# A change to a kernel

A Trainium2 kernel in Tile for eight cores. Each change is traced through the code before it is run; then its result is given, and at the end why.

## The inputs

From the reference program:

~~~python
D_MODEL = 1024
BATCH = 1
SEQ = 256
DEPTH = 2
GRID_W = 64
CTX_LEN = 256
CHUNK = 128
A_GROUP_DIM = 128
A_GROUPS = D_MODEL // A_GROUP_DIM
D_A = A_GROUPS * A_GROUP_DIM
R_HEADS = 4
R_QK_DIM = D_MODEL // 8
R_V_DIM = D_MODEL // 4
D_RQK = R_HEADS * R_QK_DIM
D_RV = R_HEADS * R_V_DIM
D_IN = 2 * D_A + 2 * D_RQK + 2 * D_RV + 2 * D_MODEL
KV_START = 2 * D_A + D_RQK
KV_END = KV_START + D_RQK + D_RV
ROPE_BASE = 10000.0
MOE_GROUPS = 4
EXPERTS_PER_GROUP = 8
N_EXPERTS = MOE_GROUPS * EXPERTS_PER_GROUP
TOP_K = 2
EXPERT_FF = D_MODEL // 2
MOE_BLOCK = 128
EPS = 1e-6
kernel_name = 'hybrid_sgu_retention_hmoe_dit'
_drawn_inputs = setup_float32
def setup_float32(seed: int = 0) -> dict:
    key = jax.random.key(0)
    ks = jax.random.split(key, 24)
    f32 = jnp.float32
    d = D_MODEL
    def nrm(k, shape, s):
        return jax.random.normal(k, shape, f32) * s
    base_logit = jnp.log(2.0 ** (5.0 + jnp.arange(R_HEADS, dtype=f32)) - 1.0)
    return {
        'x': nrm(ks[0], (BATCH, SEQ, d), 1.0),
        'c': nrm(ks[1], (BATCH, d), 1.0),
        'ctx': nrm(ks[2], (BATCH, CTX_LEN, d), 1.0),
        'c_ctx': nrm(ks[3], (d,), 1.0),
        'w_ada': nrm(ks[4], (DEPTH, d, 6 * d), 0.5 * d ** -0.5),
        'b_ada': nrm(ks[5], (DEPTH, 6 * d), 0.02),
        'g_mix': 1.0 + nrm(ks[6], (DEPTH, d), 0.02),
        'g_ffn': 1.0 + nrm(ks[7], (DEPTH, d), 0.02),
        'w_in': nrm(ks[8], (DEPTH, d, D_IN), d ** -0.5),
        'w_s': nrm(ks[9], (DEPTH, A_GROUPS, CHUNK, CHUNK), CHUNK ** -0.5),
        'b_s': 1.0 + nrm(ks[10], (DEPTH, A_GROUPS, CHUNK), 0.02),
        'g_sgu': 1.0 + nrm(ks[11], (DEPTH, D_A), 0.02),
        'decay_logit': base_logit + nrm(ks[12], (DEPTH, 2, R_HEADS), 0.1),
        'w_pa': nrm(ks[13], (DEPTH, D_A, d), D_A ** -0.5),
        'w_pb': nrm(ks[14], (DEPTH, D_RV, d), D_RV ** -0.5),
        'w_out': nrm(ks[15], (DEPTH, d, d), d ** -0.5),
        'w_group': nrm(ks[16], (DEPTH, d, MOE_GROUPS), d ** -0.5),
        'b_group': nrm(ks[17], (DEPTH, MOE_GROUPS), 0.01),
        'w_erouter': nrm(ks[18], (DEPTH, d, N_EXPERTS), d ** -0.5),
        'b_erouter': nrm(ks[19], (DEPTH, N_EXPERTS), 0.01),
        'w1': nrm(ks[20], (DEPTH, N_EXPERTS, d, EXPERT_FF), d ** -0.5),
        'w3': nrm(ks[21], (DEPTH, N_EXPERTS, d, EXPERT_FF), d ** -0.5),
        'w2': nrm(ks[22], (DEPTH, N_EXPERTS, EXPERT_FF, d), EXPERT_FF ** -0.5),
        'g_final': 1.0 + nrm(ks[23], (d,), 0.02),
    }
def setup_float32(seed=0):
    import zlib
    import numpy as np
    out = dict(_drawn_inputs(seed))
    spreads = {}
    factors = {'g_mix': 4.774,
     'g_ffn': 3.173,
     'b_s': 5.356,
     'g_sgu': 8.0,
     'b_group': 8.0,
     'b_erouter': 6.847,
     'g_final': 2.905}
    for name, (base, spread) in spreads.items():
        noise = np.random.default_rng([zlib.crc32(name.encode()), seed]).standard_normal(out[name].shape)
        drawn = base * np.exp(spread * noise) if base else spread * noise
        out[name] = jnp.asarray(drawn.astype(out[name].dtype))
    for name, factor in factors.items():
        out[name] = (out[name] * factor).astype(out[name].dtype)
    return out
def setup_inputs():
    return {k: jnp.asarray(v).astype(jnp.bfloat16) for k, v in setup_float32(0).items()}
~~~

## The kernel

This version passes the check below. Parts that the changes do not touch are left out, as marked.

~~~python
import numpy as np
from concourse import mybir
import concourse.bass as bass
from concourse.kernels.custom_comms import mesh
F32 = mybir.dt.float32
F16 = mybir.dt.float16
BF = mybir.dt.bfloat16
I32 = mybir.dt.int32
AF = mybir.ActivationFunctionType
OP = mybir.AluOpType
AX = mybir.AxisListType
E = mybir.EngineType
G8 = [list(range(8))]
ALL8 = ("core_a", "core_b", "hbm")
Q4 = ("core_a", "core_b")
CAP = 64
EPS = 1e-6
def input_shard_spec():
    return {
        "g_ffn": (None, ALL8), "g_final": (ALL8,),
        "w_s": (None, Q4, None, None), "b_s": (None, Q4, None), "g_sgu": (None, Q4),
        "decay_logit": (None, None, Q4),
        "w_pa": (None, None, ALL8), "w_pb": (None, None, ALL8), "w_out": (None, None, ALL8),
        "w_group": (None, ALL8, None), "w_erouter": (None, ALL8, None),
        "w1": (None, ALL8, None, None), "w3": (None, ALL8, None, None), "w2": (None, ALL8, None, None),
    }
def _tables():
    inv = (10000.0 ** (-np.arange(32, dtype=np.float32) / 32)).astype(np.float32)
    n = np.arange(256)
    ang = np.concatenate([(n // 64).astype(np.float32)[:, None] * inv, (n % 64).astype(np.float32)[:, None] * inv], 1)
    rot = np.stack([np.repeat(np.cos(ang), 2, 1).T, np.repeat(np.sin(ang), 2, 1).T], 1).astype(np.float32)
    ex = np.zeros((2, 128, 4, 2, 128), np.float32)
    for j in range(2):
        i = j * 128 + np.arange(128)[None, :]
        for ch in range(2):
            m = ch * 128 + np.arange(128)[:, None]
            ex[j, :, 2 * ch, 0] = np.maximum(i - m, 0)
            ex[j, :, 2 * ch, 1] = np.maximum(m - i, 0)
            ex[j, :, 2 * ch + 1, 0] = 256 + i - m
            ex[j, :, 2 * ch + 1, 1] = 256 - i + m
    eye = np.eye(128, dtype=np.float32)
    sw = np.zeros((128, 128), np.float32)
    a = np.arange(0, 128, 2)
    sw[a + 1, a] = -1.0
    sw[a, a + 1] = 1.0
    tri = np.triu(np.ones((128, 128), np.float32), 1)
    c16 = np.stack([eye, sw, tri, np.ones((128, 128), np.float32)], 1).astype(np.float16)
    return dict(rot=rot.astype(np.float16), ex=ex.astype(np.float16), c16=c16, eye=eye)
def kernel(tc, ins, outs):
    with tc.manual_schedule(engines={E.PE, E.Activation, E.DVE}):
        _kernel(tc, ins, outs)
def _kernel(tc, ins, outs):
    nc = tc.nc
    V, S, P, T = nc.vector, nc.scalar, nc.gpsimd, nc.tensor
    pid = nc.partition_id()
    hv = pid // 2
    jv = pid % 2
    tabs = {k: nc.inline_tensor(v, name="tab_" + k) for k, v in _tables().items()}
    wq = []
    def after(i, first):
        tc.add_manual_dep(i.ins, first.ins.name, mybir.DependencyInfo(mybir.DependencyClass.Sync, mybir.DependencyReason.DATA), reason="order")
    pace = [4]
    def wdma(out, in_, behind=None):
        ahead = pace[0]
        i = nc.sync.dma_start(out=out, in_=in_)
        if behind is not None:
            after(i, behind)
        if len(wq) >= ahead:
            after(i, wq[-ahead])
        wq.append(i)
        return i
    turn = [0]
    def stream(aux):
        if aux:
            return "aux"
        turn[0] = (turn[0] + 1) % 4
        return "s%d" % turn[0]
    def gather8(dst, src, pat="R p f -> S p R f", aux=False):
        mesh.tile_mesh_allgather_device(tc, dst, src, pat, replica_groups=G8, stream=stream(aux))
    cp = tc.sbuf_pool(name="consts", bufs=1)
# ... lines 81 to 85 left out
    with cp as cp, wp as wp, ep as ep, ap_ as ac, xp as xp, pp as pp:
        def psum(dt=F32):
            return pp.tile([128, 512 if dt == F32 else 1024], dt, name="ps" if dt == F32 else "psh", tag="ps")
        def rsqrt_pool(a):
            V.tensor_scalar(out=a, in0=a, scalar1=EPS, scalar2=None, op0=OP.add)
            P.tensor_tensor(out=a, in0=a, in1=mhalf[:, :a.shape[-1]], op=OP.pow)
        def rsqrt_act(a):
            S.activation(a, a, AF.Sqrt, scale=1.0 / 1024, bias=epst[:, 0:1])
            V.reciprocal(a, a)
        def warm(src, k):
            pw = psum()
            w = src.shape[-1]
            for i in range(k):
                T.matmul(pw[:, :w], lhsT=src[:, 0:128], rhs=src, start=True, stop=True)
        rows = lambda ap: ap.rearrange("(a p) -> a p", p=128)
        vecA = cp.tile([16, 128], BF, name="vecA")
        S.dma_start(out=vecA[0:8, :], in_=rows(ins["c"][0]))
        S.dma_start(out=vecA[8:16, :], in_=rows(ins["c_ctx"][:]))
        dlb = cp.tile([128, 4], BF, name="dlb")
        S.dma_start(out=dlb[:], in_=ins["decay_logit"][:].rearrange("l d o -> (l d o)").partition_broadcast(128))
        wad0 = ac.tile([128, 8, 256], BF, name="wad0", tag="t4b")
        adv = ins["w_ada"].rearrange("l (k p) c -> l p k c", p=128)
        xin = xp.tile([128, 2, 2, 1024], BF, name="xin", tag="x8")
# ... lines 109 to 114 left out
        NB = 14
        vecB = cp.tile([NB, 128], BF, name="vecB")
        c16 = cp.tile([128, 4, 128], F16, name="c16")
        P.dma_start(out=c16[:], in_=tabs["c16"][:])
        vecD = cp.tile([32, 128], BF, name="vecD")
        P.dma_start(out=vecD[0:16, :], in_=rows(ins["b_ada"][0, 0:2048]))
        P.dma_start(out=vecD[16:24, :], in_=rows(ins["g_mix"][0]))
        P.dma_start(out=vecD[24:32, :], in_=rows(ins["b_ada"][1, 0:1024]))
        for l in range(2):
            P.dma_start(out=vecB[6 * l:6 * l + 6, :], in_=ins["b_ada"][l].rearrange("(s d p) -> s d p", d=8, p=128)[:, bass.ds(pid, 1), :].rearrange("s o p -> (s o) p"))
        P.dma_start(out=vecB[12:14, :], in_=ins["g_mix"][:, bass.ds(pid * 128, 128)])
        ident, swp, tri, ones16 = (c16[:, i, :] for i in range(4))
        vecC = cp.tile([7, 128], BF, name="vecC")
        def load_win(l, names, behind=None):
            win = ins["w_in"][l].rearrange("(k p) c -> p k c", p=128)
            w = {}
            for nm in names:
                if nm in ("w_pa", "w_pb", "w_out"):
                    width, src = 128, ins[nm][l].rearrange("(k p) c -> p k c", p=128)
                else:
                    off, width, idx = {"u": (0, 256, hv), "va": (1024, 256, hv), "q": (2048, 128, hv), "k": (2560, 128, hv), "v": (3072, 256, hv),
                                       "gr": (4096, 256, hv), "ga": (5120, 128, pid), "gb": (6144, 128, pid)}[nm]
                    src = win[:, :, bass.ds(idx * width + off, width)]
                t = wp.tile([128, 8, width], BF, name="w_" + nm, tag="w_" + nm)
                for q in range(2):
                    wdma(t[:, 4 * q:4 * q + 4, :], src[:, 4 * q:4 * q + 4, :], behind=behind)
                w[nm] = t
            return w
        w1a = ep.tile([128, 4, 8, 512], BF, name="w1a")
        w3a = ep.tile([128, 4, 8, 512], BF, name="w3a")
        w2a = ep.tile([128, 4, 4, 1024], BF, name="w2a")
        def load_expert(l, e):
            for t, nm in ((w1a, "w1"), (w3a, "w3")):
                src = ins[nm][l, e].rearrange("(k p) c -> p k c", p=128)
                for q in range(4):
                    wdma(t[:, e, 2 * q:2 * q + 2, :], src[:, 2 * q:2 * q + 2, :])
            src = ins["w2"][l, e].rearrange("(k p) c -> p k c", p=128)
            for q in range(4):
                wdma(w2a[:, e, q:q + 1, :], src[:, q:q + 1, :])
        NAMES1 = ("k", "q", "va", "v", "u", "gr", "ga", "gb")
        NAMES2 = ("w_pa", "w_pb", "w_out")
        eye32 = cp.tile([128, 128], F32, name="eye32")
        ext = ac.tile([128, 4, 2, 128], F16, name="ext", tag="cw")
        rot = cp.tile([128, 2, 256], F16, name="rot")
        rotq = cp.tile([128, 2, 128], F16, name="rotq")
        wsb = ac.tile([128, 4, 128], BF, name="wsb", tag="on")
        bsb = cp.tile([128, 4, 128], BF, name="bsb")
        brb = cp.tile([128, 2, 36], BF, name="brb")
        wrb = cp.tile([128, 2, 36], BF, name="wrb")
        wts = load_win(0, NAMES1[:2])
        wdma(rot[:], tabs["rot"][:])
        wdma(ext[:], tabs["ex"][bass.ds(jv, 1)].rearrange("a p k d n -> p (a k) d n"))
        wts.update(load_win(0, NAMES1[2:4]))
        def load_tables():
            wdma(wsb[:], ins["w_s"][:].rearrange("l g (a i) q -> (l g a) i q", i=4))
            wdma(bsb[:], ins["b_s"][:].rearrange("l b p -> (l b) p").partition_broadcast(128))
            after(P.dma_start(out=vecC[0:2, :], in_=ins["g_ffn"][:]), marks[-1])
            after(P.dma_start(out=vecC[2:6, :], in_=ins["g_sgu"].rearrange("l (b p) -> (l b) p", p=128)), marks[-1])
            after(P.dma_start(out=vecC[6:7, :], in_=ins["g_final"].rearrange("(o p) -> o p", o=1)), marks[-1])
            after(P.dma_start(out=eye32[:], in_=tabs["eye"][:]), marks[-1])
            after(P.dma_start(out=brb[:, :, 0:4], in_=ins["b_group"][:].partition_broadcast(128)), marks[-1])
            after(P.dma_start(out=brb[:, :, 4:36], in_=ins["b_erouter"][:].partition_broadcast(128)), marks[-1])
            after(P.dma_start(out=wrb[:, :, 0:4], in_=ins["w_group"].rearrange("l p e -> p l e")), marks[-1])
            after(P.dma_start(out=wrb[:, :, 4:36], in_=ins["w_erouter"].rearrange("l p e -> p l e")), marks[-1])
        ones32 = cp.tile([128, 128], F32, name="ones32")
        V.memset(ones32[:], 1.0)
        iot = cp.tile([128, CAP], F16, name="iot")
        P.iota(iot[:], pattern=[[1, CAP]], base=0, channel_multiplier=0, allow_small_or_imprecise_dtypes=True)
        mhalf = cp.tile([128, 4], F32, name="mhalf")
        V.memset(mhalf[:], -0.5)
        epst = cp.tile([128, 1], F32, name="epst")
        V.memset(epst[:], EPS)
        onesb = cp.tile([128, 1], BF, name="onesb")
        V.memset(onesb[:], 1.0)
        identb = cp.tile([128, 128], BF, name="identb")
        V.tensor_copy(identb[:], ident)
        pv = psum(BF)
        T.transpose(pv[:, 0:16], vecA[:], identb[:16, :16])
        vA = cp.tile([128, 16], F32, name="vA")
        V.tensor_copy(vA[:], pv[:, 0:16])
        cs = cp.tile([128, 2, 8], F16, name="cs")
        th = cp.tile([128, 16], F32, name="th")
        tiny0 = cp.tile([128, 1], F32, name="tiny0")
        xs = cp.tile([128, 2, 2], F32, name="xs")
        junk = [ac.tile([128, 1024], F16, name="junk", tag=tg) for tg in ("t4a", "t2c")]
        def square(ty):
            S.activation(junk[0][:], xin[:, ty, 0], AF.Square, accum_out=xs[:, ty, 0:1])
            V.tensor_tensor_reduce(out=junk[1][:], in0=xin[:, ty, 1], in1=xin[:, ty, 1], scale=1.0, scalar=0.0, op0=OP.mult, op1=OP.add, accum_out=xs[:, ty, 1:2])
        def rstd(ty):
            V.tensor_scalar(out=xs[:, ty], in0=xs[:, ty], scalar1=1.0 / 1024, scalar2=None, op0=OP.mult)
            rsqrt_pool(xs[:, ty])
        def norm(ty):
            V.tensor_scalar(out=xn[:, ty, 0], in0=xin[:, ty, 0], scalar1=xs[:, ty, 0:1], scalar2=None, op0=OP.mult)
            V.tensor_scalar(out=xn[:, ty, 1], in0=xin[:, ty, 1], scalar1=xs[:, ty, 1:2], scalar2=None, op0=OP.mult)
        def transp(ty):
            for kh in range(2):
                px = psum(F16)
                for k in range(4):
                    for j in range(2):
                        T.transpose(px[:, (2 * k + j) * 128:(2 * k + j + 1) * 128], xn[:, ty, j, (4 * kh + k) * 128:(4 * kh + k + 1) * 128], ident)
                pxs.append(px)
        marks = []
        def modulate(ty):
            for k in (0, 4, 1, 5, 2, 6, 3, 7):
                src = pxs[2 * ty + k // 4][:, k % 4 * 256:k % 4 * 256 + 256]
                if k >= 4:
                    S.activation(hT[:, ty, k, :], src, AF.Identity, scale=A1f[:, k, ty:ty + 1], bias=shf[:, k, ty:ty + 1])
                else:
                    i = V.tensor_scalar(out=hT[:, ty, k, :], in0=src, scalar1=A1f[:, k, ty:ty + 1], scalar2=shf[:, k, ty:ty + 1], op0=OP.mult, op1=OP.add)
                    marks.append(i)
        own = [cp.tile([128, 6, 2], F32, name=f"own{l}") for l in range(2)]
        A1 = cp.tile([128, 2], F32, name="A1")
        vc = cp.tile([128, 24], F32, name="vc")
        vd = cp.tile([128, 32], F32, name="vd")
        xn = xp.tile([128, 2, 2, 1024], F16, name="xn", tag="x8")
        hT = xp.tile([128, 2, 8, 256], F16, name="hT", tag="x8")
# ... lines 231 to 238 left out
        dec = cp.tile([128, 2, 4, 128], F16, name="dec")
        dl = cp.tile([128, 4], F32, name="dl")
        t4 = cp.tile([128, 4], F32, name="t4")
# ... lines 242 to 246 left out
        mine0 = cp.tile([128, 4], F32, name="mine0a")
        V.tensor_copy(mine0[:], pm[:, 0:4])
        mf = cp.tile([128, 8, 4], F32, name="mods0a")
# ... lines 250 to 262 left out
        shf = cp.tile([128, 8, 2], F32, name="shf")
        A1f = cp.tile([128, 8, 2], F32, name="A1f")
# ... lines 265 to 273 left out
        xT = cp.tile([128, 2, 2, 128], F32, name="xT")
        pxx = psum(BF)
        xobs = []
        def own_block():
            xob = ac.tile([128, 2, 2, 128], BF, name="xob", tag="mT")
            V.tensor_copy(xob[:].rearrange("p t j k -> p (t j) k"), xin[:].rearrange("p t j d -> p (t j) d")[:, :, bass.ds(pid * 128, 128)])
            return xob
        def own_x(xob):
            for t in range(4):
                T.transpose(pxx[:, t * 128:(t + 1) * 128], xob[:, t // 2, t % 2, :], identb[:])
            V.tensor_copy(xT[:].rearrange("p t j k -> p (t j k)"), pxx[:, :512])
        dtmp = {}
        def decay_a(l):
            ta = ac.tile([128, 4, 2, 128], F32, name="ta", tag="t4b")
            for d in range(2):
                V.tensor_scalar(out=ta[:, :, d, :], in0=ext[:, :, d, :], scalar1=dl[:, 2 * l + d:2 * l + d + 1], scalar2=None, op0=OP.mult)
            for ch in range(2):
                V.tensor_add(ta[:, 2 * ch, 0, :], ta[:, 2 * ch, 0, :], ta[:, 2 * ch, 1, :])
            S.activation(ta[:].rearrange("p a b c -> p (a b c)"), ta[:].rearrange("p a b c -> p (a b c)"), AF.Exp)
            dtmp[l] = ta
        def decay_b(l):
            ta = dtmp[l]
            for ch in range(2):
                V.tensor_add(ta[:, 2 * ch + 1, 0, :], ta[:, 2 * ch + 1, 0, :], ta[:, 2 * ch + 1, 1, :])
            V.tensor_scalar(out=dec[:, l], in0=ta[:, :, 0, :], scalar1=128.0 ** -0.5, scalar2=None, op0=OP.mult)
        decay_a(0)
        wsT = cp.tile([128, 4, 128], BF, name="wsT")
        def late_constants():
            pvc = psum(BF)
            T.transpose(pvc[:, 0:7], vecC[:], identb[:7, :7])
            pw = psum(BF)
            for i in range(4):
                T.transpose(pw[:, i * 128:(i + 1) * 128], wsb[:, i, :], identb[:])
            V.tensor_copy(vc[:, 14:21], pvc[:, 0:7])
            V.tensor_copy(wsT[:].rearrange("q g (a i) -> q i g a", i=4), pw[:, :512].rearrange("q (i g a) -> q i g a", i=4, g=4))
        def adaln(l, tiles):
            q = tiles[0].shape[1] // 128
            pm = psum()
            for k in range(8):
                for i in range(q):
                    T.matmul(pm[:, 2 * i:2 * i + 2], lhsT=tiles[k][:, i * 128:(i + 1) * 128], rhs=cs[:, :, k], start=(k == 0 and i == 0), stop=(k == 7), skip_group_check=True)
            mine = cp.tile([128, 12], F32, name=f"mine{l}")
            V.tensor_copy(mine[:, :2 * q], pm[:, :2 * q])
            mods = cp.tile([128, 8, 12], F32, name=f"mods{l}")
            gather8(mods[:].rearrange("p r f -> p (r f)")[:, :16 * q].rearrange("p (r f) -> p r f", r=8), mine[:, :2 * q], aux=True)
            return mods[:].rearrange("p r f -> p (r f)")[:, :16 * q].rearrange("p (s d c) -> p s d c", d=8, c=2)
        lay = [dict(), dict()]
        def own_mods(l, full, s0):
            o = own[l]
            V.tensor_tensor(out=o[:, s0:6], in0=full[:, :, bass.ds(pid, 1), :].rearrange("p s o c -> p (s o) c"),
                            in1=vc[:, 6 * l + s0:6 * l + 6].unsqueeze(2).to_broadcast([128, 6 - s0, 2]), op=OP.add)
            if s0 == 0:
                V.tensor_scalar(out=A1[:], in0=o[:, 1], scalar1=1.0, scalar2=vc[:, 12 + l:13 + l], op0=OP.add, op1=OP.mult)
        def prep_a(l):
            nt = 2 if l == 0 else 1
            o = own[l]
            A2 = cp.tile([128, 2], F32, name=f"A2_{l}")
            V.tensor_scalar(out=A2[:], in0=o[:, 4], scalar1=1.0, scalar2=vc[:, 14 + l:15 + l], op0=OP.add, op1=OP.mult)
            gt1h = cp.tile([128, 2], F32, name=f"gt1h_{l}")
            V.tensor_scalar(out=gt1h[:], in0=o[:, 2], scalar1=0.5, scalar2=None, op0=OP.mult)
            wr = cp.tile([128, 36], F32, name=f"wr_{l}")
            V.tensor_copy(wr[:], wrb[:, l])
            wrA = cp.tile([128, 2, 36], F32, name=f"wrA_{l}")
            B2b = cp.tile([128, 2, 128], F32, name=f"B2b_{l}")
            pcb = psum()
            for ty in range(nt):
                V.tensor_scalar(out=wrA[:, ty], in0=wr[:], scalar1=A2[:, ty:ty + 1], scalar2=None, op0=OP.mult)
                T.matmul(pcb[0:1, ty * 36:ty * 36 + 36], lhsT=o[:, 3, ty:ty + 1], rhs=wr[:], start=True, stop=True)
                dg = ac.tile([128, 128], F32, name="dg", tag="bb", bufs=2)
                V.tensor_scalar(out=dg[:], in0=eye32[:], scalar1=o[:, 3, ty:ty + 1], scalar2=None, op0=OP.mult)
                T.matmul(pcb[:, 128 + ty * 128:256 + ty * 128], lhsT=ones32[:], rhs=dg[:], start=True, stop=True)
            cbs = ac.tile([1, 72], F32, name="cbs", tag="cbs")
            V.tensor_copy(cbs[:, :nt * 36], pcb[0:1, :nt * 36])
            cba = ac.tile([8, 72], F32, name="cba", tag="cba")
# ... lines 348 to 350 left out
        def prep_b(l):
            nt = 2 if l == 0 else 1
            cB = cp.tile([128, 2, 12], F32, name=f"cB_{l}")
            pcs = psum()
            T.matmul(pcs[:, :nt * 36], lhsT=ones32[0:8, :], rhs=lay[l]["cba"][:, :nt * 36], start=True, stop=True)
            for lo, n, src in ((0, 4, slice(0, 4)), (4, 8, bass.ds(hv * 8 + 4, 8))):
                V.tensor_tensor(out=cB[:, :nt, lo:lo + n], in0=pcs[:, :nt * 36].rearrange("p (t e) -> p t e", t=nt)[:, :, src], in1=brb[:, l, src].unsqueeze(1).to_broadcast([128, nt, n]), op=OP.add)
            lay[l]["cB"] = cB
        def layer(l, hT, wts, hook):
            nt = 2 if l == 0 else 1
            n = nt * 128
            M = 2 * n
            NT = 2 * nt
            h_tile = lambda k, j, ty: hT[:, ty, k, j * 128:j * 128 + 128]
            h_all = lambda k: hT[:, :nt, k, :].rearrange("p t (j m) -> p j t m", j=2)
            def x8(nm):
                t = xp.tile([128, 8, 512], F16, name=nm, tag="x8")
                return t[:].rearrange("p r f -> p (r f)")[:, :8 * M].rearrange("p (r f) -> p r f", r=8)
            kT = ac.tile([128, 2, 2, 128], F16, name="kT", tag="kT")
            qT = ac.tile([128, 256], F16, name="qT", tag="qT")
            rt = ac.tile([128, 384], F32, name="rt", tag="t2a")
            rt2 = ac.tile([128, 384], F32, name="rt2", tag="t2b")
            vg = ac.tile([128, 2, 256], F32, name="vg", tag="t2c")
            st = ac.tile([128, 2, 2], F32, name="st", tag="st")
            sqv = ac.tile([128, 256], F32, name="sqv", tag="sqv")
            sta = ac.tile([128, 8, 4], F32, name="sta", tag="sta")
            uT = ac.tile([128, 512], F16, name="uT", tag="uT")
            v16 = ac.tile([128, 4, 256], F16, name="v16", tag="t2d")
            sc = ac.tile([128, 6, 128], F16, name="sc", tag="sc")
            mu = ac.tile([128, 2, 2], F32, name="mu", tag="mu")
            m2 = ac.tile([128, 2], F32, name="m2", tag="m2")
            vn = ac.tile([128, 2, 256], F16, name="vn", tag="vn")
            ho = ac.tile([128, 2, 8, 128], F16, name="ho", tag="t4a") if l == 0 else None
            def gelu_stats(pva):
                for ty in range(nt):
                    S.activation(vg[:, ty], pva[:, ty * 256:ty * 256 + 256], AF.Gelu_apprx_tanh, accum_out=st[:, ty, 0:1])
                for ty in range(nt):
                    S.activation(sqv[:], vg[:, ty], AF.Square, accum_out=st[:, ty, 1:2])
                gather8(sta[:, :, :2 * nt], st[:, :nt].rearrange("p a b -> p (a b)"))
            def rotary_a():
                V.tensor_tensor(out=rt2[:, 0:256].rearrange("p (a b) -> p a b", a=2), in0=kT[:, :, 0, :], in1=rot[:, 0, :].rearrange("p (a b) -> p a b", a=2), op=OP.mult)
                V.tensor_tensor(out=rt2[:, 256:384], in0=qT[:, 0:128], in1=rotq[:, 0, :], op=OP.mult)
            def rotary_b():
                psw = psum()
                T.matmul(psw[:, 0:256], lhsT=swp, rhs=kT[:, :, 0, :], start=True, stop=True)
                T.matmul(psw[:, 256:384], lhsT=swp, rhs=qT[:, 0:128], start=True, stop=True)
                V.tensor_tensor(out=rt[:, 0:256], in0=psw[:, 0:256], in1=rot[:, 1, :], op=OP.mult)
                V.tensor_tensor(out=rt[:, 256:384], in0=psw[:, 256:384], in1=rotq[:, 1, :], op=OP.mult)
                V.tensor_tensor(out=kT[:, :, 0, :], in0=rt[:, 0:256].rearrange("p (a b) -> p a b", a=2), in1=rt2[:, 0:256].rearrange("p (a b) -> p a b", a=2), op=OP.add)
                V.tensor_tensor(out=qT[:, 0:128], in0=rt[:, 256:384], in1=rt2[:, 256:384], op=OP.add)
            def scores():
                psc = psum()
                for t in range(4):
                    T.matmul(psc[:, t * 128:(t + 1) * 128], lhsT=kT[:, t // 2, t % 2, :], rhs=qT[:, 0:128], start=True, stop=True)
                V.tensor_tensor(out=sc[:, 0:4, :].rearrange("p a b -> p (a b)"), in0=psc[:, :512], in1=dec[:, l].rearrange("p a b -> p (a b)"), op=OP.mult)
            def va_stats():
                V.tensor_reduce(out=mu[:, :nt], in_=sta[:, :, :2 * nt].rearrange("p (h j) (t s) -> p j t s h", j=2, s=2)[:, bass.ds(jv, 1)].rearrange("p o t s h -> p (o t) s h"), axis=AX.X, op=OP.add)
                V.tensor_scalar(out=mu[:, :nt], in0=mu[:, :nt], scalar1=1.0 / 1024, scalar2=None, op0=OP.mult)
                V.tensor_tensor(out=m2[:, :nt], in0=mu[:, :nt, 0], in1=mu[:, :nt, 0], op=OP.mult)
                V.tensor_tensor(out=mu[:, :nt, 1], in0=mu[:, :nt, 1], in1=m2[:, :nt], op=OP.subtract)
                V.tensor_scalar(out=mu[:, :nt, 1], in0=mu[:, :nt, 1], scalar1=0.0, scalar2=EPS, op0=OP.max, op1=OP.add)
                P.tensor_tensor(out=mu[:, :nt, 1], in0=mu[:, :nt, 1], in1=mhalf[:, :nt], op=OP.pow)
            def gate_a():
                for ty in range(nt):
                    V.tensor_scalar(out=vn[:, ty], in0=vg[:, ty], scalar1=mu[:, ty, 0:1], scalar2=mu[:, ty, 1:2], op0=OP.subtract, op1=OP.mult)
            def projT(nm):
                p_ = psum()
                for b in range(2):
                    for k in range(8):
                        T.matmul(p_[:, b * n:(b + 1) * n], lhsT=wts[nm][:, k, b * 128:(b + 1) * 128], rhs=ho[:, :nt, k, :], start=(k == 0), stop=(k == 7))
                return p_[:, :M]
            def front0():
                def keys(ty):
                    pk = psum()
                    for k in range(8):
                        T.matmul(pk[:, :256], lhsT=wts["k"][:, k, :], rhs=hT[:, ty, k, :], start=(k == 0), stop=(k == 7))
                    (V.tensor_copy if ty == 0 else S.copy)(kT[:, :, ty, :], pk[:, :256].rearrange("p (j m) -> p j m", j=2))
                def own_tokens(ty):
                    V.tensor_copy(ho[:, ty], hT[:, ty].rearrange("p k (j m) -> p k j m", j=2)[:, :, bass.ds(jv, 1), :].rearrange("p k o m -> p k (o m)"))
                def values(j):
                    pvv = psum()
                    for ty in range(2):
                        for k in range(8):
                            T.matmul(pvv[:, ty * 256:ty * 256 + 256], lhsT=h_tile(k, j, ty), rhs=wts["v"][:, k, :], start=(k == 0), stop=(k == 7))
                    S.copy(v16[:, 2 * j:2 * j + 2, :].rearrange("p a b -> p (a b)"), pvv[:, :512])
# ... lines 436 to 459 left out
            def front1():
                ho1 = ac.tile([128, 8, 130], F16, name="ho1", tag="t4a")
                V.tensor_copy(ho1[:, :, 128:129], d1["sh"][:, :, 0:1])
                V.tensor_copy(ho1[:, :, 0:128], hT[:, 0, :, 0:256].rearrange("p k (j m) -> p k j m", j=2)[:, :, bass.ds(jv, 1), :].rearrange("p k o m -> p k (o m)"))
                def keys(ty):
                    pk = psum()
                    for k in range(8):
                        T.matmul(pk[:, :257], lhsT=wts["k"][:, k, :], rhs=hT[:, ty, k, 0:257], start=(k == 0), stop=(k == 7))
                    return pk
                def keys_out(ty, pk):
                    tk = ac.tile([128, 256], F32, name="tk", tag="ea", bufs=2)
                    V.tensor_tensor(out=tk[:], in0=pk[:, 0:256], in1=rb[:, ty], op=OP.mult)
                    S.copy(kb[:, ty:ty + 1], pk[:, 256:257])
                    S.activation(kT[:, :, ty, :], tk[:].rearrange("p (j m) -> p j m", j=2), AF.Identity, bias=kb[:, ty:ty + 1])
                def values(ty):
                    pvv = psum()
                    for j in range(2):
                        for k in range(8):
                            T.matmul(pvv[:, j * 256:j * 256 + 256], lhsT=hT[:, ty, k, j * 128:j * 128 + 128], rhs=wts["v"][:, k, :], start=(k == 0), stop=(k == 7))
                    return pvv
                def values_out(ty, pvv):
                    for j in range(2):
                        V.scalar_tensor_tensor(out=v16[:, 2 * j + ty, :], in0=pvv[:, j * 256:j * 256 + 256], scalar=rs1[:, 2 * ty + j:2 * ty + j + 1], in1=bt[:, 1 + ty], op0=OP.mult, op1=OP.add)
                kb = ac.tile([128, 8], F32, name="kb", tag="kb")
                rso = ac.tile([128, 1], F32, name="rso", tag="rso")
# ... lines 485 to 493 left out
                vaN = ac.tile([128, 256], F32, name="vaN", tag="ea", bufs=2)
# ... lines 495 to 498 left out
                tq = ac.tile([128, 256], F32, name="tq", tag="ea", bufs=2)
# ... lines 500 to 521 left out
            def proj1(nm, ho1):
                p_ = psum()
                for b in range(2):
                    for k in range(8):
                        T.matmul(p_[:, b * 129:b * 129 + 129], lhsT=wts[nm][:, k, b * 128:(b + 1) * 128], rhs=ho1[:, k, 0:129], start=(k == 0), stop=(k == 7))
                return p_[:, 0:258].rearrange("p (b m) -> p b m", b=2)
            def scaled(p_):
                t_ = ac.tile([128, 2, 128], F32, name="tsc", tag="ea", bufs=2)
                V.tensor_tensor(out=t_[:], in0=p_[:, :, 0:128], in1=rbo[:].unsqueeze(1).to_broadcast([128, 2, 128]), op=OP.mult)
                return t_
# ... lines 532 to 541 left out
            mv = ac.tile([128, 2, 2], F32, name="mv", tag="mv")
            on = ac.tile([128, 2, 256], F16, name="on", tag="on")
            bn = ac.tile([128, 2, 6], F32, name="bn", tag="bn")
            def norm_b():
                for ty in range(nt):
                    V.bn_stats(out=bn[:, ty], in_=po[:, ty * 256:ty * 256 + 256])
                for ty in range(nt):
                    V.bn_aggr(out=mv[:, ty], in_=bn[:, ty])
                rsqrt_pool(mv[:, :nt, 1])
# ... lines 551 to 553 left out
            else:
                ts = scaled(pgr)
                pg = ac.tile([128, 256], F32, name="pgs", tag="sqv")
                gb = ac.tile([128, 2], F32, name="gb", tag="bsc", bufs=2)
# ... lines 558 to 562 left out
            def gating():
                for b in range(2):
                    for ty in range(nt):
                        T.matmul(psg[:, b * n + ty * 128:b * n + ty * 128 + 128], lhsT=vn[:, ty, b * 128:(b + 1) * 128], rhs=wsT[:, 2 * l + b, :], start=True, stop=True)
            gating()
            gr = ac.tile([128, 512], F32, name="gr", tag="t2b")
# ... lines 569 to 573 left out
            sy = ac.tile([128, 512], F32, name="sy", tag="t2a")
# ... lines 575 to 577 left out
            ya = ac.tile([128, 512], F16, name="ya", tag="ya")
# ... lines 579 to 588 left out
            yb = ac.tile([128, 512], F16, name="yb", tag="yb")
# ... lines 590 to 592 left out
            sg = ac.tile([128, 2, 512], F16, name="sg", tag="t2e")
            for ab, nm in ((0, "ga"), (1, "gb")):
# ... lines 595 to 599 left out
                else:
                    for k in range(8):
                        T.matmul(pg_[:, :257], lhsT=wts[nm][:, k, :], rhs=hT[:, 0, k, 0:257], start=(k == 0), stop=(k == 7))
                    tg = ac.tile([128, 256], F32, name="tg", tag="ea", bufs=2)
                    bg = ac.tile([128, 2], F32, name="bg", tag="bsc", bufs=2)
# ... lines 605 to 608 left out
            tm = ac.tile([128, 2, 512], F32, name="tm", tag="t4b")
# ... lines 610 to 617 left out
            mT = ac.tile([128, 512], F16, name="mT", tag="mT")
# ... lines 619 to 630 left out
            sq = ac.tile([128, 2, 2, 128], BF, name="sq", tag="t2a")
# ... lines 632 to 637 left out
            st2 = ac.tile([128, 4 * 37], F32, name="st2", tag="st2")
            V.tensor_copy(st2[:, :NT * 37], pl[:, :NT * 37])
            sa2 = xp.tile([128, 8, 256], F32, name="sa2", tag="x8")
            sa = sa2[:].rearrange("p r f -> p (r f)")[:, :8 * NT * 37].rearrange("p (r f) -> p r f", r=8)
            gather8(sa, st2[:, :NT * 37])
            xA = ac.tile([128, 2, 2, 128], F32, name="xA", tag="t2b")
# ... lines 644 to 648 left out
            tiny = ac.tile([128, 1], F32, name="tiny", tag="tiny")
# ... lines 650 to 653 left out
            rs = ac.tile([128, 4], F32, name="rs", tag="rs")
            V.tensor_reduce(out=rs[:, :NT], in_=sa[:, :, NT * 36:].rearrange("p r f -> p f r"), axis=AX.X, op=OP.add)
            S.activation(rs[:, :NT], rs[:, :NT], AF.Sqrt, scale=1.0 / 1024, bias=epst[:, 0:1])
            lgn = ac.tile([128, NT, 12], F32, name="lgn", tag="lgn")
# ... lines 658 to 661 left out
            h2 = ac.tile([128, 4, 128], F16, name="h2", tag="h2")
# ... lines 663 to 669 left out
            def small(nm, *shape):
                return ac.tile([128, *shape], F32, name="r_" + nm, tag="r_" + nm)
# ... lines 672 to 677 left out
            sl = ac.tile([128, NT, 4], F16, name="r_sl", tag="r_sl")
# ... lines 679 to 687 left out
            pm_ = ac.tile([128, NT, 4], F16, name="r_pm", tag="r_pm")
# ... lines 689 to 692 left out
            oh = ac.tile([128, 4, 4, CAP], F16, name="oh", tag="t2c")
            V.tensor_tensor(out=oh[:, :NT].rearrange("p n e s -> p (n e) s"), in0=iot[:].unsqueeze(1).to_broadcast([128, 4 * NT, CAP]),
                            in1=pm_[:].rearrange("p n e -> p (n e)").unsqueeze(2).to_broadcast([128, 4 * NT, CAP]), op=OP.is_equal)
            ci = ac.tile([1, 12], I32, name="ci", tag="ci")
# ... lines 697 to 728 left out
            ohw = ac.tile([128, 4, 4 * CAP], F16, name="ohw", tag="t2d")
            P.tensor_tensor(out=ohw[:, :NT].rearrange("p n (e s) -> p (n e) s", e=4), in0=oh[:, :NT].rearrange("p n e s -> p (n e) s"),
                            in1=i1[:].rearrange("p n e -> p (n e)").unsqueeze(2).to_broadcast([128, 4 * NT, CAP]), op=OP.mult)
            warm(h2[:, :NT].rearrange("p t f -> p (t f)"), 7)
            xg = ac.tile([128, 8, 4 * CAP], F16, name="xg", tag="t4a")
            for hh in range(4):
                pg_ = psum()
                for b in range(2):
                    for t in range(NT):
                        T.matmul(pg_[:, b * 256:(b + 1) * 256], lhsT=ha[:, 2 * hh + b, t * 128:(t + 1) * 128],
                                 rhs=oh[:, t].rearrange("p e s -> p (e s)"), start=(t == 0), stop=(t == NT - 1))
                (V.tensor_copy if hh % 2 else S.copy)(xg[:, 2 * hh:2 * hh + 2, :].rearrange("p a b -> p (a b)"), pg_[:, :512])
            y16 = ac.tile([128, 2, 1024], F16, name="y16", tag="t4b")
            cw = ac.tile([128, 2, 512], F16, name="cw", tag="cw")
            act = {}
            eng = [E.PE, E.Activation, E.DVE, E.Pool, E.SP]
            more = [nc.values_load(ci[0:1, e:e + 1], engines=eng, min_val=0, max_val=n * 2 // CAP) for e in range(4 if l == 0 else 0)]
            most = nc.values_load(ci[0:1, 4:5], engines=eng, min_val=0, max_val=n * 2)
            one = lambda e: slice(e, e + 1) if isinstance(e, int) else bass.ds(e, 1)
            def expert(t, e):
                return t[:, e] if isinstance(e, int) else t[:, bass.ds(e, 1)].rearrange("p o k f -> p (o k) f")
            def up(e, xe=None):
                w1, w3 = expert(w1a, e), expert(w3a, e)
                x_ = xe
                if xe is None:
                    x_ = xg[:, :, e * CAP:(e + 1) * CAP]
                p1 = psum()
                for wi, w in ((0, w1), (1, w3)):
                    for k in range(8):
                        for fb in range(4):
                            T.matmul(p1[:, wi * 256 + fb * 64:wi * 256 + fb * 64 + 64], lhsT=w[:, k, fb * 128:(fb + 1) * 128], rhs=x_[:, k, :], start=(wi == 0 and k == 0 and fb == 0), stop=(k == 7), skip_group_check=True)
                ta = ac.tile([128, 256], F32, name="ea", tag="ea", bufs=2)
                S.activation(ta[:], p1[:, 0:256], AF.Tanh, scale=0.5)
                V.scalar_tensor_tensor(out=ta[:], in0=ta[:], scalar=1.0, in1=p1[:, 0:256], op0=OP.add, op1=OP.mult)
                at = ac.tile([128, 4, CAP], F16, name="at", tag="at", bufs=4)
                V.scalar_tensor_tensor(out=at[:].rearrange("p a b -> p (a b)"), in0=ta[:], scalar=0.5, in1=p1[:, 256:512], op0=OP.mult, op1=OP.mult)
                if xe is not None:
                    return at
                act[e] = at
            def down(pr):
                py = [psum(), psum()]
                for fb in range(4):
                    for hf in range(2):
                        for o in range(2):
                            T.matmul(py[hf][o * 64:o * 64 + 64, :], lhsT=act[2 * pr + o][:, fb, :], rhs=w2a[:, 2 * pr + o, fb, hf * 512:(hf + 1) * 512], start=(fb == 0), stop=(fb == 3))
                for hf in range(2):
                    (S.copy if hf == 0 else V.tensor_copy)(y16[:, pr, hf * 512:(hf + 1) * 512], py[hf][:])
            up(0)
            hook("expert", 0)
            for pr in range(2):
                pc = psum(F16)
                for t in range(NT):
                    T.transpose(pc[:, t * 128:(t + 1) * 128], ohw[:, t, pr * 128:(pr + 1) * 128], ident)
                S.copy(cw[:, pr, :M], pc[:, :M])
            up(1)
            hook("expert", 1)
            up(2)
            hook("expert", 2)
            up(3)
            hook("expert", 3)
            down(0)
            down(1)
            as_ = x8("asrc")
            for db in range(8):
                pc = psum()
                for pr in range(2):
                    T.matmul(pc[:, :M], lhsT=y16[:, pr, db * 128:(db + 1) * 128], rhs=cw[:, pr, :M], start=(pr == 0), stop=(pr == 1))
                (V.tensor_copy if db % 2 else S.copy)(as_[:, db, :], pc[:, :M])
            def further(e, pmo):
                V.tensor_scalar(out=pmo[:], in0=pmo[:], scalar1=-float(CAP), scalar2=None, op0=OP.add)
                oo = ac.tile([128, 4, CAP], F16, name="oo", tag="qT")
                V.tensor_tensor(out=oo[:, :NT], in0=iot[:].unsqueeze(1).to_broadcast([128, NT, CAP]), in1=pmo[:].unsqueeze(2).to_broadcast([128, NT, CAP]), op=OP.is_equal)
                xo = xg[:].rearrange("p k s -> p (k s)")[:, 0:8 * CAP].rearrange("p (k s) -> p k s", k=8)
                pg_ = psum()
                for b in range(8):
                    for t in range(NT):
                        T.matmul(pg_[:, b * CAP:(b + 1) * CAP], lhsT=ha[:, b, t * 128:(t + 1) * 128], rhs=oo[:, t], start=(t == 0), stop=(t == NT - 1))
                V.tensor_copy(xo.rearrange("p k s -> p (k s)"), pg_[:, :8 * CAP])
                ao = up(e, xo)
                V.tensor_tensor(out=oo[:, :NT], in0=oo[:, :NT], in1=i1[:, :, one(e)].to_broadcast([128, NT, CAP]), op=OP.mult)
                pc = psum(F16)
                for t in range(NT):
                    T.transpose(pc[0:CAP, t * 128:(t + 1) * 128], oo[:, t], ident)
                S.copy(cw[0:CAP, 0, :M], pc[0:CAP, :M])
                for hf in range(2):
                    py = psum()
                    for fb in range(4):
                        T.matmul(py[0:CAP, :], lhsT=ao[:, fb, :], rhs=expert(w2a, e)[:, fb, hf * 512:(hf + 1) * 512], start=(fb == 0), stop=(fb == 3))
                    (S.copy if hf == 0 else V.tensor_copy)(y16[0:CAP, 0, hf * 512:(hf + 1) * 512], py[0:CAP, :])
                for db in range(8):
                    pc = psum()
                    T.matmul(pc[:, :M], lhsT=y16[0:CAP, 0, db * 128:(db + 1) * 128], rhs=cw[0:CAP, 0, :M], start=True, stop=True)
                    V.tensor_tensor(out=as_[:, db, :], in0=as_[:, db, :], in1=pc[:, :M], op=OP.add)
            with tc.If(most > CAP):
                pmo = ac.tile([128, NT], F16, name="pmo", tag="pmo")
                def passes(at, shift):
                    with tc.For_i(0, 4) as e:
                        V.tensor_scalar(out=pmo[:].unsqueeze(2), in0=pm_[:, :, bass.ds(e, 1)], scalar1=-float(shift), scalar2=None, op0=OP.add)
                        left = nc.values_load(ci[0:1, bass.ds(e + at, 1)], engines=eng, min_val=0, max_val=n * 2 // CAP)
                        with tc.For_i(0, left):
                            further(e, pmo)
                if l == 1:
                    passes(0, 0)
                else:
                    for e in range(4):
                        with tc.If(more[e] > 0):
                            V.tensor_copy(pmo[:], pm_[:, :, e])
                            further(e, pmo)
                    with tc.If(most > 2 * CAP):
                        passes(8, CAP)
            hook("combined")
            ar = x8("arec")
            mesh.tile_mesh_alltoall_device(tc, ar, as_, "R p S f -> S p R f", replica_groups=G8, stream=stream(False))
            hook("sent")
            if l == 1:
                warm(as_[:, 7, :], 14)
            pz = psum()
            for r in range(8):
                T.matmul(pz[:, :M], lhsT=ident, rhs=ar[:, r, :], start=(r == 0), stop=(r == 7))
            hook("summed")
            for ty in range(nt):
                V.scalar_tensor_tensor(out=xT[:, ty], in0=pz[:, :M].rearrange("p (j t k) -> p j t k", j=2, t=nt)[:, :, ty, :], scalar=own[l][:, 5, ty:ty + 1], in1=xT[:, ty], op0=OP.mult, op1=OP.add)
        adr0 = w2a[:, 3].rearrange("p a b -> p (a b)").rearrange("p (k c) -> p k c", k=8)
        wts1, mods, adr1, d1 = {}, {}, [], {}
        def hook0(at, x=None):
            if at == "start":
                load_tables()
                wts.update(load_win(0, NAMES1[4:]))
                for q in range(4):
                    wdma(adr0[:, 2 * q:2 * q + 2, :], adv[0][:, 2 * q:2 * q + 2, bass.ds(pid * 512 + 2048, 512)])
                wts.update(load_win(0, NAMES2))
                load_expert(0, 0)
                load_expert(0, 1)
            elif at == "rotary":
                V.tensor_copy(rotq[:], rot[:, :, bass.ds(jv * 128, 128)])
                decay_b(0)
                xobs.append(own_block())
# ... lines 866 to 879 left out
            elif at == "expert" and x == 0:
                for nm, ks, width in (("ga", (0,), 1024), ("gb", (1,), 1024), ("w_pa", (2,), 1024), ("w_pb", (3,), 1024), ("w_out", (4,), 1024), ("gr", (5, 6), 2048), ("u", (7,), 2048)):
                    t = wp.tile([128, width], BF, name="adr1", tag="w_" + nm)
# ... lines 883 to 893 left out
            elif at == "sent":
# ... lines 895 to 897 left out
                d1["shB"] = ac.tile([128, 8, 2, 128], F16, name="shB", tag="t4b")
# ... lines 899 to 901 left out
        def hook1(at, x=None):
            if at == "scales":
                scales()
            elif at == "rb":
                row_scales(0)
            elif at == "rbc":
                row_scales(1)
            elif at == "stats":
                prep_b(1)
        d1["sh"] = cp.tile([128, 8, 2], F16, name="sh1")
        hR = xp.tile([128, 2, 8, 258], F16, name="hR", tag="x8")
        bt = ac.tile([128, 3, 256], F16, name="bt", tag="t2e")
        pbs = []
        def shift_products(i):
            pb = psum()
            for a, (nm, ty) in enumerate(((("va", 0), ("v", 0)), (("v", 1),))[i]):
                for k in range(8):
                    T.matmul(pb[:, a * 256:a * 256 + 256], lhsT=d1["shB"][:, k, ty, :], rhs=wts1[nm][:, k, :], start=(k == 0), stop=(k == 7))
            pbs.append(pb)
        layer(0, hT, wts, hook0)
        hA = ac.tile([128, 2, 256], F16, name="hA", tag="hs")
        sq = ac.tile([128, 2, 2, 128], BF, name="sq", tag="t2a")
# ... lines 924 to 931 left out
        col = ac.tile([128, 4], F32, name="col", tag="col")
        V.tensor_copy(col[:], pr[:, 0:4])
        call = cp.tile([128, 8, 4], F32, name="call")
# ... lines 935 to 937 left out
        tiny = ac.tile([128, 1], F32, name="tiny", tag="tiny")
# ... lines 939 to 943 left out
        rs1 = ac.tile([128, 4], F32, name="rs1", tag="rs")
        dgr = ac.tile([128, 4, 128], F16, name="dgr", tag="uT")
        rb = ac.tile([128, 2, 256], F16, name="rb", tag="rb")
        rbo = ac.tile([128, 128], F16, name="rbo", tag="rbo")
        prb = psum()
        def scales():
            V.tensor_reduce(out=rs1[:], in_=call[:].rearrange("p r f -> p f r"), axis=AX.X, op=OP.add)
            rsqrt_act(rs1[:])
            S.activation(tiny[:], ones32[:, 0:1], AF.Gelu_apprx_tanh)
        def row_scales(ty):
            for t in (2 * ty, 2 * ty + 1):
                V.tensor_scalar(out=dgr[:, t], in0=ident, scalar1=rs1[:, t:t + 1], scalar2=None, op0=OP.mult)
            T.matmul(prb[:, ty * 256:ty * 256 + 256], lhsT=ones16, rhs=dgr[:, 2 * ty:2 * ty + 2].rearrange("p a b -> p (a b)"), start=True, stop=True)
            V.tensor_copy(rb[:, ty], prb[:, ty * 256:ty * 256 + 256])
            if ty == 0:
                V.tensor_copy(rbo[:], rb[:, 0, bass.ds(jv * 128, 128)])
        layer(1, hR, wts1, hook1)
        of = ac.tile([128, 2, 128], F32, name="of", tag="t2b")
        ob = ac.tile([128, 2, 128], F16, name="ob", tag="hs")
        oall = wp.tile([128, 2, 1024], F16, name="oall", tag="w_gr")
        onrm = wp.tile([128, 2, 1024], BF, name="onrm", tag="w_u")
        pf = psum()
        sqf = ac.tile([128, 2, 128], BF, name="sqf", tag="t2a")
        fcol = ac.tile([128, 2], F32, name="fcol", tag="sscol")
        fall = ac.tile([128, 8, 2], F32, name="fall", tag="ssall")
# ... lines 969 to 979 left out
        rsf = ac.tile([128, 2], F32, name="rsf", tag="ssr")
# ... lines 981 to 988 left out
~~~

## The check

Each version is built for the chip and then run in the instruction-level simulator with its race detector on. The run must end, and the outputs must be finite and agree with the reference within bounds. A version can fail by a data race, a semaphore race, a deadlock, NaN or inf, wrong values, a read of memory that it has not written, or a refusal by the build. The simulator fills memory that was never written with NaN and refuses most reads of bytes that still belong to an earlier tile. Tile gives a tile its slot at its first write; tiles of one tag take their slots in the order in which the code first writes them, while other ready work may be reordered; a deadlock over slots is found when the kernel is built.

## Change 1, to the kernel above

~~~diff
--- before.py
+++ after.py
@@ -45,7 +45,7 @@
     sw[a, a + 1] = 1.0
     tri = np.triu(np.ones((128, 128), np.float32), 1)
     c16 = np.stack([eye, sw, tri, np.ones((128, 128), np.float32)], 1).astype(np.float16)
-    return dict(rot=rot.astype(np.float16), ex=ex.astype(np.float16), c16=c16, eye=eye)
+    return dict(rot=rot.astype(np.float16), ex=ex.astype(np.float16), c16=c16)
 def kernel(tc, ins, outs):
     with tc.manual_schedule(engines={E.PE, E.Activation, E.DVE}):
         _kernel(tc, ins, outs)
@@ -167,15 +167,16 @@
         wts.update(load_win(0, NAMES1[2:4]))
         def load_tables():
             wdma(wsb[:], ins["w_s"][:].rearrange("l g (a i) q -> (l g a) i q", i=4))
-            wdma(bsb[:], ins["b_s"][:].rearrange("l b p -> (l b) p").partition_broadcast(128))
+            after(P.dma_start(out=rows1[:, 0:512], in_=ins["b_s"][:].rearrange("l b p -> (l b p)").rearrange("(o f) -> o f", o=1)), marks[-1])
             after(P.dma_start(out=vecC[0:2, :], in_=ins["g_ffn"][:]), marks[-1])
             after(P.dma_start(out=vecC[2:6, :], in_=ins["g_sgu"].rearrange("l (b p) -> (l b) p", p=128)), marks[-1])
             after(P.dma_start(out=vecC[6:7, :], in_=ins["g_final"].rearrange("(o p) -> o p", o=1)), marks[-1])
-            after(P.dma_start(out=eye32[:], in_=tabs["eye"][:]), marks[-1])
-            after(P.dma_start(out=brb[:, :, 0:4], in_=ins["b_group"][:].partition_broadcast(128)), marks[-1])
-            after(P.dma_start(out=brb[:, :, 4:36], in_=ins["b_erouter"][:].partition_broadcast(128)), marks[-1])
+            after(P.dma_start(out=rows2[:, 0:8], in_=ins["b_group"][:].rearrange("l e -> (l e)").rearrange("(o f) -> o f", o=1)), marks[-1])
+            after(P.dma_start(out=rows2[:, 8:72], in_=ins["b_erouter"][:].rearrange("l e -> (l e)").rearrange("(o f) -> o f", o=1)), marks[-1])
             after(P.dma_start(out=wrb[:, :, 0:4], in_=ins["w_group"].rearrange("l p e -> p l e")), marks[-1])
             after(P.dma_start(out=wrb[:, :, 4:36], in_=ins["w_erouter"].rearrange("l p e -> p l e")), marks[-1])
+        rows1 = ac.tile([1, 512], BF, name="rows1", tag="ya")
+        rows2 = ac.tile([1, 72], BF, name="rows2", tag="cbs")
         ones32 = cp.tile([128, 128], F32, name="ones32")
         V.memset(ones32[:], 1.0)
         iot = cp.tile([128, CAP], F16, name="iot")
@@ -304,7 +305,15 @@
             pw = psum(BF)
             for i in range(4):
                 T.transpose(pw[:, i * 128:(i + 1) * 128], wsb[:, i, :], identb[:])
+            pb1 = psum()
+            T.matmul(pb1[:, :512], lhsT=ones16[0:1, :], rhs=rows1[:, 0:512], start=True, stop=True)
+            pb2 = psum()
+            T.matmul(pb2[:, :72], lhsT=ones16[0:1, :], rhs=rows2[:], start=True, stop=True)
             V.tensor_copy(vc[:, 14:21], pvc[:, 0:7])
+            S.copy(bsb[:].rearrange("p a b -> p (a b)"), pb1[:, :512])
+            S.copy(brb[:, :, 0:4], pb2[:, 0:8].rearrange("p (l e) -> p l e", l=2))
+            S.copy(brb[:, :, 4:36], pb2[:, 8:72].rearrange("p (l e) -> p l e", l=2))
+            S.copy(eye32[:], ident)
             V.tensor_copy(wsT[:].rearrange("q g (a i) -> q i g a", i=4), pw[:, :512].rearrange("q (i g a) -> q i g a", i=4, g=4))
         def adaln(l, tiles):
             q = tiles[0].shape[1] // 128
@@ -747,7 +756,7 @@
             one = lambda e: slice(e, e + 1) if isinstance(e, int) else bass.ds(e, 1)
             def expert(t, e):
                 return t[:, e] if isinstance(e, int) else t[:, bass.ds(e, 1)].rearrange("p o k f -> p (o k) f")
-            def up(e, xe=None):
+            def up(e, xe=None, keep=False):
                 w1, w3 = expert(w1a, e), expert(w3a, e)
                 x_ = xe
                 if xe is None:
@@ -757,6 +766,8 @@
                     for k in range(8):
                         for fb in range(4):
                             T.matmul(p1[:, wi * 256 + fb * 64:wi * 256 + fb * 64 + 64], lhsT=w[:, k, fb * 128:(fb + 1) * 128], rhs=x_[:, k, :], start=(wi == 0 and k == 0 and fb == 0), stop=(k == 7), skip_group_check=True)
+                        if keep and k % 2 and k < 7:
+                            warm(xg[:, 0:2, :].rearrange("p a b -> p (a b)"), 1)
                 ta = ac.tile([128, 256], F32, name="ea", tag="ea", bufs=2)
                 S.activation(ta[:], p1[:, 0:256], AF.Tanh, scale=0.5)
                 V.scalar_tensor_tensor(out=ta[:], in0=ta[:], scalar=1.0, in1=p1[:, 0:256], op0=OP.add, op1=OP.mult)
@@ -784,9 +795,13 @@
             hook("expert", 1)
             up(2)
             hook("expert", 2)
-            up(3)
-            hook("expert", 3)
-            down(0)
+            if l == 0:
+                up(3)
+                hook("expert", 3)
+                down(0)
+            else:
+                down(0)
+                up(3, keep=True)
             down(1)
             as_ = x8("asrc")
             for db in range(8):
@@ -841,7 +856,7 @@
             mesh.tile_mesh_alltoall_device(tc, ar, as_, "R p S f -> S p R f", replica_groups=G8, stream=stream(False))
             hook("sent")
             if l == 1:
-                warm(as_[:, 7, :], 14)
+                warm(as_[:, 7, :], 6)
             pz = psum()
             for r in range(8):
                 T.matmul(pz[:, :M], lhsT=ident, rhs=ar[:, r, :], start=(r == 0), stop=(r == 7))
~~~

### Trace

**Step 1. The hunks in order.**
- Hunk 1: `_tables` drops `eye`, so `tabs["eye"]` no longer exists.
- Hunk 2: in `load_tables`, the broadcast DMAs into `bsb` and `brb` and the table DMA into `eye32` are gone. Three Pool-queue DMAs fill one-partition tiles instead: `rows1` [1,512] BF (tag `ya`) and `rows2` [1,72] BF (tag `cbs`).
- Hunk 3: `late_constants` takes two more banks, `pb1` and `pb2`, for K=1 matmuls that spread the rows over 128 partitions. Four `S.copy` then write `bsb`, `brb` (twice) and `eye32`.
- Hunks 4 and 5: `up` gains `keep`, which calls `warm` inside its k loop.
- Hunk 6: for l == 1 the order becomes `down(0)`, `up(3, keep=True)`, `down(1)`, and `hook("expert", 3)` is not called.
- Hunk 7: the `warm` count after the all-to-all goes from 14 to 6.

**Step 2. Does anything still ask for `tabs["eye"]`?** The only printed reader was `out=eye32[:], in_=tabs["eye"][:]`, removed in the same diff. In `_tables`, the local `eye` still feeds `c16`. No missing key shows in the printed lines.

**Step 3. The `rows1` DMA, its shapes by hand.** The source is `ins["b_s"][:].rearrange("l b p -> (l b p)").rearrange("(o f) -> o f", o=1)`. The reference gives `b_s` shape (2, 8, 128). The shard spec `(None, Q4, None)` divides dim 1 by four, leaving [2, 2, 128] on a core.

If the first rearrange maps l=2, b=2, p=128 to `(l b) p`, as in the removed line, that is [4, 128], two dimensions. The removed line had that rank: its broadcast filled `bsb`, declared `[128, 4, 128]`.

The second rearrange has the left side `(o f)`, a single group, which describes a one-dimensional operand. On that reading it is applied to [4, 128]. With o=1 the pattern can name one axis only; on that reading the other axis has no name in it. Is some reading of it still legal?
- If the group is matched to the first axis, f = 4 and the result is [1, 4], against a destination `rows1[:, 0:512]` of [1, 512].
- If the extra axis were carried along, the result would be [1, 4, 128], again not the destination's shape.
- Only flattening first would give [1, 512], and on that reading `p` stays outside the group.

So the pattern's rank does not agree with the operand's.

**Step 4. Is that a false alarm, judged by the sibling lines?** For `b_group` the first pattern is `"l e -> (l e)"`, giving one axis of 2·4 = 8, and `(o f)` with o=1 gives [1, 8], which fits `rows2[:, 0:8]`. For `b_erouter`, 2·32 = 64 fits columns 8:72. `g_final` is one-dimensional when `(o p) -> o p` is applied. Each of these meets `(o f)` with one axis; on that reading of the `b_s` line, it alone does not. The line runs while the kernel is being traced, since `hook0("start")` calls `load_tables()`. The mismatch is therefore met at build time, before any instruction executes.

**Step 5. Writers and readers of the new tiles.** `rows1` and `rows2` are created before the printed hook definitions, so the closures find the names. `rows1` takes 512·2 = 1024 bytes, the same as `ya` [128,512] F16; `rows2` takes 144 bytes against 288 for `cbs`. Could `ya` take the slot before the rows are read? `gating()` reads `wsT`, which `late_constants` writes, and `ya` is declared after `gating()`. `prep_a` reads `vc[:, 14+l]`, also written by `late_constants`, before it writes `cbs`. So both rows are consumed before their slots' next tenants. The call site of `late_constants` is in left-out lines.

**Step 6. `eye32`, `brb` and `bsb` under their new writers.** `prep_a` multiplies `eye32` after reading `vc[:, 14:21]`; both now come from `late_constants`. `prep_b` reads `brb` together with `cba`, which comes after `prep_a`. The reader of `bsb` is left out and no guess is made at it. Values: a K=1 product of 1.0 with a bf16 number is exact in fp32, and the copy back to bf16 is exact. Column order in `pb2` is l-major for both parts, matching `p (l e) -> p l e`.

**Step 7. Operand legality in hunk 3.** `ones16[0:1, :]` is F16 with one partition and the row is BF on partition 0, so both operands start at the same partition. `pb1[:, :512]` is 2048 bytes, one bank. The Trainium skill's PSUM page states the output limit of 512 fp32 columns, which 512 meets exactly. ScalarE reads PSUM and writes SBUF, which is allowed. Four `ps` tiles are open at once where two were; the pool's depth is left out, so a slot deadlock cannot be counted.

**Step 8. `keep` and the reordering.** In `up(3, keep=True)` the k loop of wi=0 calls `warm` after k = 1, 3, 5, and not after 0, 2, 4, 6 or 7; wi=1 does the same, six in all. Each writes its own `psum()` tile with `start=True`. Does that clear `p1`'s bits? The PSUM page limits the clear to the bank that holds the output, and two live tiles lie in different banks, so `p1` keeps its accumulation. The operand `xg[:, 0:2, :]` flattens to 512 columns, already written by the gather loop.

`down(0)` reads `act[0]` and `act[1]`, filled by `up(0)` and `up(1)`; `down(1)` reads `act[2]` and `act[3]`, filled before it. Four `at` buffers are enough. The skipped hook does nothing for l == 1, since `hook1` has no `"expert"` case. Hunk 7 only lowers the number of unread matmuls.

**Step 9. Weighing.** Hunks 4 to 7 show no fault, and the values of hunk 3 would be right if it were reached. The fault met first is in hunk 2 on the reading of step 3: a one-axis pattern on a [4, 128] view, which cannot yield the [1, 512] destination. It depends on no schedule. The remaining doubt is whether, on that reading, the builder's rearrange tolerates the extra axis and the DMA then accepts a different shape. The forecast is a refusal while the kernel is built, at the `b_s` line.

Verdict before the run: the build refuses it (chance of passing: 10 in 100).

### Result

The version passed the check.

## Why change 1 passed

A near version was refused by the build:

~~~text
ValueError: Not enough space for pool "xch" with 24.1875 kb per partition, max_allocated=0 in MemoryType.SB. There was 23.1875 kb per partition left
Pool allocated at kernel.py:104
~~~

From that version to this one:

~~~diff
--- before.py
+++ after.py
@@ -172,9 +172,10 @@
             after(P.dma_start(out=vecC[2:6, :], in_=ins["g_sgu"].rearrange("l (b p) -> (l b) p", p=128)), marks[-1])
             after(P.dma_start(out=vecC[6:7, :], in_=ins["g_final"].rearrange("(o p) -> o p", o=1)), marks[-1])
-            after(P.dma_start(out=rows1[:, 512:520], in_=ins["b_group"][:].rearrange("l e -> (l e)").rearrange("(o f) -> o f", o=1)), marks[-1])
-            after(P.dma_start(out=rows1[:, 520:584], in_=ins["b_erouter"][:].rearrange("l e -> (l e)").rearrange("(o f) -> o f", o=1)), marks[-1])
+            after(P.dma_start(out=rows2[:, 0:8], in_=ins["b_group"][:].rearrange("l e -> (l e)").rearrange("(o f) -> o f", o=1)), marks[-1])
+            after(P.dma_start(out=rows2[:, 8:72], in_=ins["b_erouter"][:].rearrange("l e -> (l e)").rearrange("(o f) -> o f", o=1)), marks[-1])
             after(P.dma_start(out=wrb[:, :, 0:4], in_=ins["w_group"].rearrange("l p e -> p l e")), marks[-1])
             after(P.dma_start(out=wrb[:, :, 4:36], in_=ins["w_erouter"].rearrange("l p e -> p l e")), marks[-1])
-        rows1 = ac.tile([1, 584], BF, name="rows1", tag="r1")
+        rows1 = ac.tile([1, 512], BF, name="rows1", tag="ya")
+        rows2 = ac.tile([1, 72], BF, name="rows2", tag="cbs")
         ones32 = cp.tile([128, 128], F32, name="ones32")
         V.memset(ones32[:], 1.0)
@@ -308,5 +309,5 @@
             T.matmul(pb1[:, :512], lhsT=ones16[0:1, :], rhs=rows1[:, 0:512], start=True, stop=True)
             pb2 = psum()
-            T.matmul(pb2[:, :72], lhsT=ones16[0:1, :], rhs=rows1[:, 512:584], start=True, stop=True)
+            T.matmul(pb2[:, :72], lhsT=ones16[0:1, :], rhs=rows2[:], start=True, stop=True)
             V.tensor_copy(vc[:, 14:21], pvc[:, 0:7])
             S.copy(bsb[:].rearrange("p a b -> p (a b)"), pb1[:, :512])
~~~

The near version broke on SBUF space. The near version kept all the rows in `rows1 = ac.tile([1, 584], BF, name="rows1", tag="r1")`. A tag of its own adds a slot, and a one-partition tile still reserves its bytes on every partition: 584·2 = 1168. The message puts pool "xch" at 24.1875 kb with 23.1875 left, 1024 bytes short, so removing that slot is enough.

This version reuses slots. `rows1` needs 512·2 = 1024 bytes, what `ya` [128, 512] F16 already has; `rows2` needs 144 against the 288 of `cbs`. Tiles of one tag share slots sized to the largest, so the rows add nothing.

Sharing needs the rows to be consumed before the next tenants. The `pb1` and `pb2` matmuls stand in `late_constants`. `cbs` is written in `prep_a` after `A2`, which reads the `vc` columns written there; `ya` follows `gating()`, which reads the `wsT` written there. The call site is not printed; the pass shows that the order holds.

The `b_s` line, feared in the trace, was accepted by the build. Its `(l b p)` gives one axis of 512, and `(o f)` with o=1 then gives [1, 512].

On a chip. No chip run of this version is shown, and a pass in the simulator leaves that open.

The trace in hindsight. Step 3 went wrong: "So the pattern's rank does not agree with the operand's." It took the first pattern for the removed line's `(l b) p`, where the diff has `(l b p)`. The printed pattern leaves one axis, so its rank and the [1, 512] shape of `rows1[:, 0:512]` both fit. The element counts, 2·2·128 = 512 on both sides, agree as well. Step 4 repeated the misreading as a certainty, "The mismatch is therefore met at build time", and step 9 rested the verdict on it, though it named the builder's tolerance as an open doubt.

Step 5 did close the slot order, with the right byte counts (1024, and 144 against 288), but it did not ask why the rows borrow `ya` and `cbs` at all: a tag of their own would have cost space that the kernel lacks. Recounts in steps 7 and 8 hold: four `ps` tiles in `late_constants` as printed, six `warm` calls.

To carry over. When a change adds small staging tiles to a nearly full SBUF, check that they fit an existing tag's slot and are last read before that tag's next tile is written. Before forecasting a refusal from a pattern's rank, reread the pattern in the added line, not the removed one, and work out its shape from there.
